# A change to a kernel

A Trainium2 kernel in Tile. Each change is traced through the code before it is run; then its result is given, and at the end why.

## The inputs

From the reference program:

~~~python
D_MODEL = 1024
BATCH = 1
SEQ = 512
DEPTH = 2
DEC_BATCH = 8
DEC_SEQ = 8
PAST_LEN = 4096
PAGE_SIZE = 128
MIX_W = D_MODEL
ATTN_W = MIX_W // 2
HEAD_DIM = 64
N_HEADS = ATTN_W // HEAD_DIM
N_KV_HEADS = 2
GROUP = N_HEADS // N_KV_HEADS
KV_W = N_KV_HEADS * HEAD_DIM
LRU_W = MIX_W - ATTN_W
N_LRU_BLOCKS = 8
LRU_BLOCK = LRU_W // N_LRU_BLOCKS
CONV_WIDTH = 4
RG_C = 8.0
WINDOW = 128
Q_BLOCK = 128
D_FF = ((8 * D_MODEL // 3 + 127) // 128) * 128
N_MOD = 9
FFN_RES = 0.5
IN_COLS = ATTN_W + 2 * KV_W + 2 * LRU_W
SPLITS = (ATTN_W, ATTN_W + KV_W, ATTN_W + 2 * KV_W, ATTN_W + 2 * KV_W + LRU_W)
RMS_EPS = 1e-6
NEG_INF = -1e30
kernel_name = 'hymba_rglru_swa_sink_alibi_macaron_adaln_step'
_drawn_inputs = setup_inputs
def setup_inputs(seed: int = 0) -> dict:
    key = jax.random.key(seed)
    ks = list(jax.random.split(key, 40))
    def nrm(shape, scale):
        return jax.random.normal(ks.pop(), shape, jnp.float32) * scale
    u = jax.random.uniform(ks.pop(), (DEPTH, LRU_W), jnp.float32, minval=0.9, maxval=0.999)
    a_base = u ** (1.0 / RG_C)
    lru_lambda = jnp.log(a_base) - jnp.log1p(-a_base)
    return {
        'x_prompt': nrm((BATCH, SEQ, D_MODEL), 1.0),
        'x_sample': nrm((DEC_BATCH, DEC_SEQ, D_MODEL), 1.0),
        'cache_k': nrm((DEPTH, DEC_BATCH, WINDOW, N_KV_HEADS, HEAD_DIM), 1.0),
        'cache_v': nrm((DEPTH, DEC_BATCH, WINDOW, N_KV_HEADS, HEAD_DIM), 1.0),
        'state_conv': nrm((DEPTH, DEC_BATCH, CONV_WIDTH - 1, LRU_W), 1.0),
        'state_lru': nrm((DEPTH, DEC_BATCH, LRU_W), 0.5),
        'c_prompt': nrm((BATCH, D_MODEL), 1.0),
        'c_sample': nrm((DEC_BATCH, D_MODEL), 1.0),
        'w_ada': nrm((DEPTH, D_MODEL, N_MOD * D_MODEL), 0.02),
        'b_ada': nrm((DEPTH, N_MOD * D_MODEL), 0.02),
        'w1_gate': nrm((DEPTH, D_MODEL, D_FF), D_MODEL ** -0.5),
        'w1_up': nrm((DEPTH, D_MODEL, D_FF), D_MODEL ** -0.5),
        'w1_down': nrm((DEPTH, D_FF, D_MODEL), D_FF ** -0.5),
        'w_in': nrm((DEPTH, D_MODEL, IN_COLS), D_MODEL ** -0.5),
        'q_gain': 1.0 + nrm((DEPTH, HEAD_DIM), 0.05),
        'k_gain': 1.0 + nrm((DEPTH, HEAD_DIM), 0.05),
        'sinks': nrm((DEPTH, N_HEADS), 0.5),
        'conv_w': nrm((DEPTH, CONV_WIDTH, LRU_W), CONV_WIDTH ** -0.5),
        'conv_b': nrm((DEPTH, LRU_W), 0.02),
        'w_rg': nrm((DEPTH, N_LRU_BLOCKS, LRU_BLOCK, LRU_BLOCK), LRU_BLOCK ** -0.5),
        'b_rg': nrm((DEPTH, LRU_W), 0.02),
        'w_ig': nrm((DEPTH, N_LRU_BLOCKS, LRU_BLOCK, LRU_BLOCK), LRU_BLOCK ** -0.5),
        'b_ig': nrm((DEPTH, LRU_W), 0.02),
        'lru_lambda': lru_lambda,
        'beta_attn': 1.0 + nrm((DEPTH, ATTN_W), 0.05),
        'beta_lru': 1.0 + nrm((DEPTH, LRU_W), 0.05),
        'w_out': nrm((DEPTH, MIX_W, D_MODEL), MIX_W ** -0.5),
        'w2_gate': nrm((DEPTH, D_MODEL, D_FF), D_MODEL ** -0.5),
        'w2_up': nrm((DEPTH, D_MODEL, D_FF), D_MODEL ** -0.5),
        'w2_down': nrm((DEPTH, D_FF, D_MODEL), D_FF ** -0.5),
    }
def setup_inputs(seed=0):
    import zlib
    import numpy as np
    out = dict(_drawn_inputs(seed))
    spreads = {}
    factors = {'q_gain': 4.65,
     'b_rg': 8.0,
     'b_ig': 7.903,
     'beta_attn': 2.945,
     'beta_lru': 3.219,
     'sinks': 3.888}
    for name, (base, spread) in spreads.items():
        noise = np.random.default_rng([zlib.crc32(name.encode()), seed]).standard_normal(out[name].shape)
        drawn = base * np.exp(spread * noise) if base else spread * noise
        out[name] = __import__('jax').numpy.asarray(drawn.astype(out[name].dtype))
    for name, factor in factors.items():
        out[name] = (out[name] * factor).astype(out[name].dtype)
    return out
~~~

## The kernel

This version passes the check below. Parts that the changes do not touch are left out, as marked.

~~~python
from contextlib import ExitStack
import numpy as np
import concourse.bass as bass
import concourse.bacc as bacc
import concourse.tile as tile
from concourse import mybir
from concourse.bass_utils import run_bass_kernel_spmd
from concourse.masks import make_identity
F32 = mybir.dt.float32
F32R = mybir.dt.float32r
I32 = mybir.dt.int32
AF = mybir.ActivationFunctionType
# ... lines 13 to 15 left out
P = 128
D = 1024
KT = D // P
SEQ = 512
DEPTH = 2
# ... lines 21 to 23 left out
NT = NS + SEQ
HALF = NT // 2
# ... lines 26 to 35 left out
HD = 64
NH = 8
NKV = 2
G = 4
W = 128
LW = 512
LC = LW // P
QB = SEQ // W
CW = 4
EPS = 1e-6
NSEQ = 1 + NB
NEG = -1e33
MAGIC = 0x5F3759DF
SLOT = 608
STEPS = (1, 4)
PEND = ((1, 3), 0)
MA1 = (0, 2)
CF = (19, 2, 2, 1, 1, 2, 1, 1, 0, 3, 2, 0, 1, 1, 0, 0, 1, 0, 2, 1, 0, 0, 1, 1, 1, 1, 1, 0, 0, 1, 1, 0, 1, 1, 1, 0, 1, 0, 2, 0, 0, 3, 1, 0, 0, 1, 2, 0)
WCUT = (2, 2)
HEAD = 2
HOLDW = True
E1, E2, E3 = True, ((2, 4), (0, 2), (0, 1), ()), 6
GATE0 = 0
SCAN = 22
# ... lines 60 to 66 stand in the diff
TURN = (0, 1)
ATC = (0, 0)
QMUL = (0, 1, 0, 1)
# ... lines 70 to 77 stand in the diff
    i = np.arange(W)[:, None]
    j = np.arange(2 * W)[None, :]
    d = W + i - j
    prompt = np.where((d >= 0) & (d <= W), -d, NEG).astype(np.float32)
    rows = np.arange(P)
    b4, g, t = rows // 32, rows // 8 % 4, rows % 8
    sample = np.full((2, P, W + NS), NEG, np.float32)
    j = np.arange(W)[None, :]
# ... lines 86 to 88 left out
    slopes = np.zeros((P, NKV + G), np.float32)
    slopes[:, NKV:] = np.where(g[:, None] == np.arange(G), 0.0, NEG)
# ... lines 91 to 94 left out
    for kv in range(NKV):
        slopes[:, kv] = [-slope(kv * G + x) for x in g]
    qscale = np.zeros((P, G), np.float32)
    for kv in range(NKV):
        for x in range(G):
            qscale[kv * HD:(kv + 1) * HD, x] = HD ** -0.5 / slope(kv * G + x)
    return prompt, sample, slopes, qscale
class Norm:
    def __init__(self, net, srcs, width, out, pooled=()):
        self.net, self.srcs, self.width, self.out, self.mm, self.pooled = net, srcs, width, out, net.mm, pooled
    def add(self, i, bank=None):
        net, nc = self.net, self.net.nc
        if i == 0:
            self.acc = net.t("acc", [P, HALF])
            nc.scalar.activation(self.acc, self.srcs[0], AF.Square)
            return
        sq = net.t("sq", [P, HALF]) if bank is None else bank[:, :HALF]
        nc.scalar.activation(sq, self.srcs[i], AF.Square)
        r = (nc.gpsimd if i in self.pooled else nc.vector).tensor_tensor(self.acc, self.acc, sq, ALU.add)
        return None if i in self.pooled else r
    def reduce(self):
        net, nc, q = self.net, self.net.nc, 96
# ... lines 117 to 125 stand in the diff
            nc.scalar.mul(dg[:q, :], net.ident[:q, :q], y[:, c:c + 1])
            self.dgs.append(dg)
    def finish(self):
        net, q = self.net, 96
        for c, dg in enumerate(self.dgs):
            self.mm(self.rep[:, c * q:(c + 1) * q], net.ones[:q, :], dg[:q, :], start=True, stop=True)
        self.out(self.rep)
class Net:
    def __init__(self, tc, ctx, I, O):
        self.tc, self.nc, self.I, self.O = tc, tc.nc, I, O
# ... lines 136 to 143 left out
    BUFS = {"t": 14, "u": 12, "P": 4, "pT": 3, "raw": 4, "wh": 4, "wl": 4, "hn": 4, "sq": 2, "acc": 2, "nt": 3, "mod": 2,
            "tiny": 8, "blk": 1, "diag": 3, "kv0": 1, "pack": 1, "sm": 16, "qs": 1}
    BANKS = {"mm": 3, "sc": 2, "tp": 1, "pv": 1, "nrm": 1}
    def t(self, tag, shape, dt=F32):
        self.n += 1
        return self.sp.tile(shape, dt, tag=tag, name=f"{tag}_{self.n}", bufs=self.BUFS[tag])
    def slot(self, shape, dt=F32, tag="t"):
        n = 1
        for s in shape[1:]:
            n *= s
        tl = self.t(tag, [P, {"t": SLOT, "u": NT}.get(tag, 512)], dt)
        v = tl[:shape[0], :n]
        if len(shape) == 3:
            v = v.rearrange("p (a b) -> p a b", b=shape[2])
        return v
    def ps(self, tag="mm"):
        self.n += 1
        return self.pp.tile([P, 512], F32, tag=tag, name=f"ps_{tag}_{self.n}", bufs=self.BANKS[tag])
    def const(self, name, shape, dt=F32):
        return self.cp.tile(shape, dt, name=name, tag=name)
# ... lines 164 to 176 left out
    def copy(self, out, in_):
        self.flip ^= 1
        if self.flip:
            self.nc.vector.tensor_copy(out, in_)
        else:
            self.nc.scalar.copy(out, in_)
    def split(self, hi, lo, src, pool=False):
        a = self.nc.scalar.copy(hi, src)
        b = (self.nc.gpsimd if pool else self.nc.vector).tensor_tensor(lo, src, hi.bitcast(F32), ALU.subtract)
# ... lines 186 to 190 left out
    def mm3(self, out, ws, xs, pin=False, mid=None):
        n = len(ws)
        mm = self.mm if pin else self.nc.tensor.matmul
        for k, ((wh, wl), (xh, xl)) in enumerate(zip(ws, xs)):
# ... lines 195 to 203 left out
    def open_w(self, srcs):
        ws = []
        for tag, src in zip("ttur", srcs):
# ... lines 207 to 209 left out
            for kh in range(2):
                hi, lo = [raw[:, kh, i] if tag == "r" else self.slot([P, 4, P], F32R, tag) for i in range(2)]
                self.split(hi, lo, src[:, 4 * kh:4 * kh + 4, :], True)
# ... lines 213 to 236 left out
    def setup(self):
        nc, I = self.nc, self.I
# ... lines 239 to 243 left out
        nc.sync.dma_start(crow[0:1, :D], I["c_prompt"])
        nc.sync.dma_start(crow[1:NSEQ, :D], I["c_sample"])
# ... lines 246 to 251 left out
        pst = self.ps("tp")
        for k in range(KT):
            src = sc if k < 4 else sc2
            self.tr(pst[:, k * 32:k * 32 + NSEQ], src[:NSEQ, (k % 4) * P:(k % 4 + 1) * P],
                                self.ident[:NSEQ, :NSEQ])
        nc.vector.tensor_copy(self.cT[:, :, :NSEQ], pst[:, :256].rearrange("p (k s) -> p k s", s=32)[:, :, :NSEQ])
        self.badaT = self.const("badaT", [P, DEPTH, 72])
        brow = self.slot([P, 256])
        nc.scalar.dma_start(brow[:72, :].rearrange("r (l c) -> r l c", c=P), I["b_ada"].rearrange("l (r c) -> r l c", c=P))
        pb = self.ps("tp")
        for l in range(DEPTH):
            self.tr(pb[:, l * 72:(l + 1) * 72], brow[:72, l * P:(l + 1) * P], self.ident[:72, :72])
        nc.vector.tensor_copy(self.badaT, pb[:, :144].rearrange("p (l r) -> p l r", l=DEPTH))
    def first_load(self, l, q):
        out = []
        for s in range(2):
            c0 = s * D + q * 256
            pieces = []
            for k, n in [(0, KT)] if q in (0, 3) else [(k, 2) for k in range(0, KT, 2)]:
                raw = self.t("raw", [P, 2048]).rearrange("p (k c) -> p k c", c=256) if n == KT else \
                    self.slot([P, 2, 256], tag="tu"[s])
                self.nc.sync.dma_start(raw, self.I["w_ada"][l].rearrange("(k p) f -> p k f", p=P)[:, k:k + n, c0:c0 + 256])
# ... lines 274 to 276 left out
    def ada_first(self, l, loads):
        nc = self.nc
        mod = self.mods[l]
        for q, raws in enumerate(loads):
# ... lines 281 to 289 left out
            tp = self.ps("tp")
            self.tr(tp[:, :P], ev[:, :P], self.ident)
            out = mod[:, :16, :].rearrange("p (a r) s -> p a r s", a=2)[:, :, 2 * q:2 * q + 2, :]
            nc.vector.tensor_tensor(
                out, tp[:, :P].rearrange("p (a r s) -> p a r s", a=2, s=32)[:, :, :, :NSEQ],
                self.badaT[:, l, :16].rearrange("p (a r) -> p a r", a=2)[:, :, 2 * q:2 * q + 2].unsqueeze(3)
                .to_broadcast([P, 2, 2, NSEQ]), ALU.add)
            sc = mod[:, 8 + 2 * q:10 + 2 * q, :]
            nc.vector.tensor_scalar(sc, sc, 1.0, None, ALU.add)
            yield
    def load_x(self):
        nc, I = self.nc, self.I
        self.xT = self.const("xT", [P, KT, NT])
        self.ss = self.t("tiny", [P, 16])[:, :5]
        nc.gpsimd.memset(self.ss, 1.0)
        for t in range(5):
            rows, col = (NS, 0) if t == 0 else (P, NS + (t - 1) * P)
            xr = self.t("wl", [P, D]) if t == 0 else self.t("hn", [P, 4, NT]).rearrange("p a b -> p (a b)")[:, :D]
            src = I["x_sample"].rearrange("b t d -> (b t) d") if t == 0 else I["x_prompt"][0, (t - 1) * P:t * P, :]
            nc.sync.dma_start(xr[:rows, :], src)
            sq = self.t("wh", [P, D])
            nc.scalar.activation(sq[:rows, :], xr[:rows, :], AF.Square, accum_out=self.ss[:rows, t:t + 1])
            for kh in range(2):
                pt = self.ps(("mm", "sc")[kh])
                for k in range(4):
                    self.tr(pt[:, k * P:k * P + rows], xr[:rows, (kh * 4 + k) * P:(kh * 4 + k + 1) * P],
                                        self.ident[:rows, :rows])
                self.copy(self.xT[:, kh * 4:kh * 4 + 4, col:col + rows],
# ... lines 318 to 326 stand in the diff
            if t % 2:
                nc.scalar.mul(dg[:r, :r], self.ident[:r, :r], y[:r, t:t + 1])
            else:
                nc.vector.tensor_scalar(dg[:r, :r], self.ident[:r, :r], y[:r, t:t + 1], None, ALU.mult)
            for h in range(2):
                c0, c1 = max(COLS[t], h * HALF), min(COLS[t] + r, (h + 1) * HALF)
                if c0 < c1:
                    self.mm(reps[h][:, c0 - h * HALF:c1 - h * HALF], self.ones[:r, :], dg[:r, c0 - COLS[t]:c1 - COLS[t]],
                            start=True, stop=True)
        self.reps = []
        for ps in reps:
            self.reps.append(self.t("sq", [P, HALF]))
            nc.scalar.copy(self.reps[-1], ps[:, :HALF])
    def params(self):
        nc, I = self.nc, self.I
        R = self.slot([P, SLOT])[:NR, :LW]
        nc.gpsimd.memset(R, 0.0)
        q = nc.sync
        for r, nm in ((R_CB, "conv_b"), (R_BR, "b_rg"), (R_BI, "b_ig"), (R_LAM, "lru_lambda"), (R_BL, "beta_lru")):
            q.dma_start(R[r:r + DEPTH, :], I[nm])
        q.dma_start(R[R_CW:R_CW + 8, :], I["conv_w"].rearrange("l t w -> (l t) w"))
        q.dma_start(R[R_SL:R_SL + 2 * NB, :], I["state_lru"].rearrange("l b w -> (l b) w"))
        q.dma_start(R[R_SC:R_SC + 6 * NB, :], I["state_conv"].rearrange("l b t w -> (l b t) w"))
        for kv in range(NKV):
# ... lines 351 to 356 stand in the diff
            nc.tensor.transpose(ptp[:, c * NR:(c + 1) * NR], R[:, c * P:(c + 1) * P], self.ident[:NR, :NR])
        nc.vector.tensor_copy(self.PT, ptp[:, :LC * NR].rearrange("p (c r) -> p c r", r=NR))
        lam = self.PT[:, :, R_LAM:R_LAM + DEPTH]
        def c8(name):
            return self.const(name, [P, LC, DEPTH])
        y, s, s2, acc, mx = c8("sy"), c8("ss"), c8("ss2"), c8("sacc"), c8("smx")
        nc.vector.scalar_tensor_tensor(y, lam, -1.0, lam, ALU.mult, ALU.min)
        nc.scalar.activation(y, y, AF.Exp)
# ... lines 365 to 379 left out
        self.hb = self.const("hb", [P, LC, 2, DEPTH])
        nc.vector.tensor_scalar(self.hb.rearrange("p c g l -> p c (g l)"), self.PT[:, :, R_BR:R_BR + 4], 0.5, None, ALU.mult)
        qs = self.const("qscale", [P, G])
        q.dma_start(qs, I["t_qscale"])
        self.qg = self.const("qg", [P, DEPTH, G])
        self.kg = self.const("kg", [P, DEPTH, HD])
        self.sk = self.const("sk", [P, DEPTH, NH])
        self.sks = self.const("sks", [P, DEPTH, NKV])
        q.dma_start(self.kg, I["k_gain"].rearrange("l d -> (l d)").unsqueeze(0).to_broadcast([P, DEPTH * HD]))
        q.dma_start(self.sk, I["sinks"].rearrange("l h -> (l h)").unsqueeze(0).to_broadcast([P, DEPTH * NH]))
        for l in range(DEPTH):
            nc.vector.tensor_scalar(self.qg[:, l, :], qs, self.PT[:, 0, R_QG + l:R_QG + l + 1], None, ALU.mult)
        self.skp = self.const("skp", [P, DEPTH, 2, 4])
        for l in range(DEPTH):
            nc.gpsimd.tensor_copy(self.skp[:, l].rearrange("p x (k j) -> p x k j", j=2),
                                  self.sk[:, l, :].rearrange("p (k x j) -> p x k j", k=NKV, j=2))
        nc.gpsimd.tensor_scalar(self.skp, self.skp, -1.0, None, ALU.mult)
        sel = self.const("sel", [P, NKV + G])
        q.dma_start(sel, I["t_slopes"])
        self.sl = sel[:, :NKV]
        tmp = self.const("sel2", [P, DEPTH * NKV, G])
        nc.vector.tensor_tensor(tmp, self.sk.rearrange("p l (k g) -> p (l k) g", g=G),
                                sel[:, NKV:].unsqueeze(1).to_broadcast([P, DEPTH * NKV, G]), ALU.add)
# ... lines 403 to 405 left out
        q.dma_start(self.ndp, I["t_prompt"])
        self.nds = self.const("nds", [P, 2, W + NS])
        q.dma_start(self.nds, I["t_sample"].rearrange("q p c -> p q c"))
    def ada_steps(self, l, first=0):
        nc = self.nc
        if first == 0:
            self.mods[l] = self.t("mod", [P, 72, NSEQ])
        mod = self.mods[l]
        for cg in range(first, 5):
# ... lines 415 to 417 left out
            for k in range(KT):
                raw = self.t("raw", [P, 2048])
                nc.sync.dma_start(raw[:, :4 * n], self.I["w_ada"][l, k * P:(k + 1) * P, cg * 2048:cg * 2048 + 4 * n])
# ... lines 421 to 428 left out
            tp = self.ps("tp")
            for i in range(nt):
                nc.tensor.transpose(tp[:, i * P:(i + 1) * P], ev[:, i * P:(i + 1) * P], self.ident)
            k0, kn = cg * 16, 4 * nt
            nc.vector.tensor_tensor(
                mod[:, k0:k0 + kn, :].rearrange("p (j i) s -> p i j s", i=nt),
                tp[:, :nt * P].rearrange("p (i j s) -> p i j s", j=4, s=32)[:, :, :, :NSEQ],
                self.badaT[:, l, k0:k0 + kn].rearrange("p (j i) -> p i j", i=nt).unsqueeze(3).to_broadcast([P, nt, 4, NSEQ]),
                ALU.add)
            if cg in (0, 2, 3):
                a = mod[:, k0 + (0 if cg == 2 else 8):k0 + (8 if cg == 2 else 16), :]
                nc.vector.tensor_scalar(a, a, 1.0, None, ALU.add)
            else:
                a = mod[:, k0:k0 + 8, :]
                nc.vector.tensor_scalar(a, a, 0.5, None, ALU.mult)
            yield
    def ada(self, n):
        for _ in range(n):
# ... lines 447 to 465 stand in the diff
        return hi, lo
    def modulate(self, hn, h, mod, s0, rep, kb=4, ks=range(KT), pooled=(), banks=None):
        nc = self.nc
        hi, lo = hn
        c0 = h * HALF
        p0 = NS if h == 0 else 0
        turn = [0]
        def mid(k=None):
# ... lines 474 to 477 left out
        for k in ks:
            if h == 0 and k % kb == 0:
                t = mid()[:, :kb * NS].rearrange("p (k c) -> p k c", c=NS)
                nc.vector.tensor_tensor(t, self.xT[:, k:k + kb, :NS], rep[:, :NS].unsqueeze(1).to_broadcast([P, kb, NS]), ALU.mult)
                t4 = t.rearrange("p k (b i) -> p k b i", i=TS)
                for base, op in ((s0 + 8, ALU.mult), (s0, ALU.add)):
                    nc.vector.tensor_tensor(t4, t4, mod[:, base + k:base + k + kb, 1:].unsqueeze(3).to_broadcast([P, kb, NB, TS]), op)
                kk = k % 4
                self.split(hi[k // 4][:, kk:kk + kb, :NS], lo[k // 4][:, kk:kk + kb, :NS], t)
            t = mid(k)[:, p0:HALF]
            nc.vector.scalar_tensor_tensor(t, self.xT[:, k, c0 + p0:c0 + HALF], mod[:, s0 + 8 + k, 0:1], rep[:, p0:HALF],
                                           ALU.mult, ALU.mult)
# ... lines 490 to 498 stand in the diff
    def xparts(self, hn, c0, n):
        return [(hn[0][k // 4][:, k % 4, c0:c0 + n], hn[1][k // 4][:, k % 4, c0:c0 + n]) for k in range(KT)]
    def update(self, m, h, ps, mod, g0):
        nc = self.nc
        c0 = h * HALF
        p0 = NS if h == 0 else 0
        if h == 0:
            tmp = ps[:, :NS].rearrange("p (b i) -> p b i", i=TS)
            nc.vector.tensor_tensor(tmp, tmp, mod[:, g0 + m, 1:].unsqueeze(2).to_broadcast([P, NB, TS]), ALU.mult)
# ... lines 508 to 511 left out
        self.upd = nc.vector.scalar_tensor_tensor(xp, ps[:, p0:HALF], mod[:, g0 + m, 0:1], xp, ALU.mult, ALU.add)
    def wsplit(self, src, shape, pool=False):
        hi = self.t("wh", [P, 1024], F32R)
        lo = self.t("wl", [P, 1024], F32R)
        a, b = shape
# ... lines 517 to 519 left out
        for i in range(n):
            p = slice(i * a // n, (i + 1) * a // n)
            self.split(hi[:, p], lo[:, p], src[:, p], pool)
        return hi, lo
    def load_pair(self, l, ws, f0):
        raws = []
        for w in ws:
            raw = self.t("raw", [P, 2048]).rearrange("p (k c) -> p k c", c=256)
            self.nc.sync.dma_start(raw, self.I[w][l].rearrange("(k p) f -> p k f", p=P)[:, :, f0 * P:(f0 + 2) * P])
            raws.append(raw)
        return raws
    def ffn(self, l, ws, wd, s0, hn, pend, nxt, groups, ada_n, wo=None, open_next=None, start=None, raws=None, after=None):
        nc, I = self.nc, self.I
        g0, mod = s0 + 16, self.mods[l]
# ... lines 534 to 536 left out
        for gi, nf in enumerate(groups):
            hid = []
            for fp in range(nf // 2):
                hts = [(self.slot([P, NT], F32R), self.slot([P, NT], F32R, "u")) for _ in range(2)]
# ... lines 541 to 544 left out
                if pn >= PLAIN[l][s0 > 0]:
                    for bs in sums:
                        pass
                    self.pair(self.load_pair(l, ws, f0 + 2 * fp), bs, hts, ada_n[gi], pn == LATE[s0 > 0])
# ... lines 549 to 575 left out
                else:
# ... lines 577 to 584 left out
                    for q in raws[1]:
                        for n, (ps, (j, h, wi)) in enumerate(zip(pss, jobs)):
# ... lines 587 to 597 left out
            if l == gi == s0 == 0:
# ... lines 599 to 610 left out
            def down(m, h, tag):
                ps = heads.pop(0) if heads else None
                self.down_part(ps or self.ps(tag), h, units[m], hid, nf, slice(nf - 2 if ps else 0, nf), pin, (m, mod, g0))
            for c0 in range(0, D, 2 * nw):
                raw = self.t("raw", [P, 2048]).rearrange("p (k c) -> p k c", k=nf)
                nc.sync.dma_start(raw, I[wd][l].rearrange("(f p) c -> p f c", p=P)[:, f0:f0 + nf, c0:c0 + 2 * nw])
# ... lines 617 to 642 left out
    def sums(self, hn):
# ... lines 644 to 646 left out
        def new(hi, lo):
            hs, ls = [[self.slot([P, 2, HALF], F32R, tag) for _ in range(2)] for tag in (hi, lo)]
            return [(hs[k // 2][:, k % 2, :], ls[k // 2][:, k % 2, :]) for k in range(4)]
# ... lines 650 to 654 left out
        for k in range(4):
            a, b = self.t("nt", [P, HALF]), self.t("sq", [P, HALF])
            tt(dve, a, b12[k][1], b11[k][1], ALU.subtract)
            tt(dve, b, b12[k][0], b11[k][0], ALU.subtract)
# ... lines 659 to 661 left out
            tt(dve, a, b22[k][0], b, ALU.subtract)
# ... lines 663 to 665 left out
            tt(dve, b, b21[k][0], a, ALU.subtract)
# ... lines 667 to 669 left out
        for k in range(4):
            a, b = self.t("acc", [P, HALF]), self.t("acc", [P, HALF])
            tt(pool, a, b22[k][0], b12[k][0], ALU.subtract)
            tt(pool, b, b22[k][1], b12[k][1], ALU.subtract)
            tt(pool, a, a, b, ALU.add)
            self.split(*b12[k], a, T3POOL)
    def part(self, src):
# ... lines 677 to 683 left out
        self.split(hi, lo, src)
        return hi, lo
    def pair(self, raws, bs, hts, ada_n, late):
        gate = [self.slot([P, NT]) for _ in range(2)]
        up = [self.slot([P, NT], tag="u") for _ in range(2)]
# ... lines 689 to 701 left out
    def quad(self, order, raw, bs, out, gate=None, hts=None):
# ... lines 703 to 711 left out
        for x, y, op in ((a11, a21, ALU.subtract), (a21, a22, ALU.add), (1, a11, ALU.subtract), (a12, 2, ALU.subtract)):
# ... lines 713 to 717 left out
        def add(c, a, b):
            nc.vector.tensor_tensor(c, a, b, ALU.add)
        while left:
            n = left.pop(0)
            if n == 1:
                pa = self.ps("mm")
                prod(pa, self.part(a11), b1, True)
                nc.scalar.copy(c11, pa[:, :HALF])
# ... lines 726 to 729 left out
            elif n == 3:
                ps = self.ps("sc")
                prod(ps, self.part(s[3]), b3, True)
                if 5 in left:
                    nc.scalar.copy(c12, ps[:, :HALF])
# ... lines 735 to 739 left out
            elif n == 6:
                prod(pa, self.part(s[2]), t2, False)
                nc.scalar.copy(c21, pa[:, :HALF])
            elif n == 5:
                prod(pa, self.part(s[1]), t1, False)
                if 3 in left:
                    nc.scalar.copy(c12, pa[:, :HALF])
                    add(c22, c12, pe[:, :HALF])
                else:
                    nc.scalar.copy(c22, pa[:, :HALF])
                    add(c12, c12, c22)
                    add(c22, c22, pe[:, :HALF])
            else:
                prod(pe, self.part(a22), t4, False)
                add(c21, c21, pe[:, :HALF])
                for i, hs in ((0, slice(0, NT)), (1, slice(HALF, NT)), (1, slice(0, HALF))):
                    c = out[i][:, hs]
# ... lines 757 to 759 left out
                    nc.vector.tensor_tensor(c, c, gate[i][:, hs], ALU.mult)
                    self.parts = self.split(hts[i][0][:, hs], hts[i][1][:, hs], c)
# ... lines 762 to 771 left out
    def down_part(self, ps, h, u, hid, nf, fs, pin=False, up=None):
        hs = slice(h * HALF, (h + 1) * HALF)
        mm = self.mm if pin else self.nc.tensor.matmul
        for f in range(nf)[fs]:
            for n, (x, y) in enumerate(((0, 0), (0, 1), (1, 0))):
                mm(ps[:, :HALF], u[x][:, f, :], hid[f][y][:, hs], start=f + n == 0, stop=f == nf - 1 and n == 2)
        if up:
            self.update(up[0], h, ps, *up[1:])
    def down(self, m, h, u, hid, nf, mod, g0, tag="mm", pin=False):
        self.down_part(self.ps(tag), h, u, hid, nf, slice(0, nf), pin, (m, mod, g0))
    def win(self, l, c0):
        raw = self.t("raw", [P, 2048]).rearrange("p (k c) -> p k c", c=256)
        self.nc.sync.dma_start(raw, self.I["w_in"][l].rearrange("(k p) f -> p k f", p=P)[:, :, c0:c0 + 256])
        return raw
    def layer_loads(self, l):
        nc, I, O = self.nc, self.I, self.O
        self.blk = blk = self.t("blk", [P, LC, 2, P])
        nc.gpsimd.memset(blk, 0.0)
        for gi, nm in enumerate(("w_rg", "w_ig")):
            for par in range(2):
                nc.sync.dma_start(blk[par * 64:par * 64 + 64, :, gi, par * 64:par * 64 + 64],
                                  I[nm][l].rearrange("(c two) i o -> two i c o", two=2)[par])
        for nm, o in (("cache_k", O[6]), ("cache_v", O[7])):
            nc.sync.dma_start(o[l, :, :W - TS], I[nm][l, :, TS:])
    def mixer(self, l, mod, hn, pend, nxt, wo, open_next):
        nc, I, O = self.nc, self.I, self.O
        PT = self.PT
# ... lines 799 to 801 left out
        for c in range(LC):
# ... lines 803 to 805 left out
            nc.gpsimd.tensor_copy(xp[:, :88].rearrange("p (b t) -> p b t", t=11)[:, :, :3],
                                  PT[:, c, R_SC + 24 * l:R_SC + 24 * l + 24].rearrange("p (b t) -> p b t", t=3))
        def done(c, h, ps):
            xp = xps[c]
            if h == 0:
                nc.scalar.copy(xp[:, :88].rearrange("p (b t) -> p b t", t=11)[:, :, 3:],
                               ps[:, :NS].rearrange("p (b t) -> p b t", t=TS))
                nc.scalar.copy(xp[:, 91:91 + HALF - NS], ps[:, NS:HALF])
                return
            nc.scalar.copy(xp[:, 91 + HALF - NS:603], ps[:, :HALF])
# ... lines 816 to 820 left out
        st = {"l": l, "mod": mod, "hn": hn, "xs": xs, "pack": pack, "xcs": xcs, "nxt": nxt, "open_next": open_next}
        fill = self.stream(st)
        def f(n=1):
            for _ in range(n):
# ... lines 825 to 827 left out
        f(next(quanta))
        caches = self.t("raw", [P, 2048]).rearrange("p (a b c) -> p a b c", a=2, c=P)
        for n, nm in enumerate(("cache_k", "cache_v")):
            nc.sync.dma_start(caches[:, n], I[nm][l].rearrange("b w k d -> w b (k d)"))
        kT = st["kT"] = self.slot([P, NT], tag="u")
        qT = [self.slot([P, NT], tag="u") for _ in range(G)]
        qs = self.t("qs", [P, 256])
        def keys(t):
# ... lines 836 to 842 stand in the diff
            for g in range(G):
                self.tr(tp[:, g * P:g * P + r], st["qtok"][t][:r, g * P:(g + 1) * P], self.ident[:r, :r])
            for g in range(G):
                if t == 0:
                    o = qs.rearrange("p (b g i) -> p g b i", g=G, i=TS)[:, g]
                    i = tp[:, g * P:g * P + r].rearrange("p (b i) -> p b i", i=TS)
                else:
                    o, i = qT[g][:, COLS[t]:COLS[t] + r], tp[:, g * P:g * P + r]
                if t and QMUL[g]:
                    nc.vector.tensor_scalar(o, i, self.qg[:, l, g:g + 1], None, ALU.mult)
                else:
                    nc.scalar.mul(o, i, self.qg[:, l, g:g + 1])
        def cache_keys(bq):
            tp = self.ps("tp")
            for b in range(4):
                self.tr(tp[:, b * P:(b + 1) * P], caches[:, 0, bq * 4 + b, :], self.ident)
            st["ckT"] = self.slot([P, 4, P], tag="pT")
            nc.scalar.copy(st["ckT"], tp.rearrange("p (b c) -> p b c", c=P))
        na = [self.merge(qT, h, [PT[:, g, R_BA + l:R_BA + l + 1] for g in range(G)], st.setdefault("al", [])) for h in range(2)]
        st["na"], st["at"] = na, qT
        def squares(h):
            if h == 0:
                st["al"] += [(self.slot([P, NT], F32R, "u"), self.slot([P, NT], F32R)) for _ in range(G)]
# ... lines 866 to 868 left out
        chains = [self.sample_chain(l, bq, kv, qs, kT, st, caches, qT) for bq in range(2) for kv in range(NKV)]
        chains += [self.prompt_chain(l, n, gp, qT, kT, st["vt"], qT) for n in range(QB) for gp in range(2)]
# ... lines 871 to 875 left out
        for i in range(len(chains) + 1):
# ... lines 877 to 883 left out
            if i:
                for _ in chains[i - 1]:
# ... lines 886 to 891 left out
    def pack_out(self, l, pack):
        nc, O = self.nc, self.O
        tp = self.ps("tp")
        for c in range(LC):
            self.tr(tp[:36, c * P:(c + 1) * P], pack[:, c, :], self.ident)
        st = self.slot([36, 512], tag="pT")
        nc.vector.tensor_copy(st, tp[:36, :])
# ... lines 899 to 902 left out
    def stream(self, st):
        nc, I, O, PT = self.nc, self.I, self.O, self.PT
        l, mod, hn, xs = st["l"], st["mod"], st["hn"], st["xs"]
# ... lines 906 to 908 left out
        def tile(w, t, out):
            ps = self.ps()
            xt = self.xparts(hn, COLS[t], P)
# ... lines 912 to 917 left out
            out(ps, t, ROWS[t])
            yield
        st["kt"], st["vt"], st["qtok"] = [], [], {}
        ss = self.t("tiny", [P, 16])
        nc.gpsimd.memset(ss, 1.0)
        def kv(ps, t, r):
            if t == 0:
                c = self.t("kv0", [P, 2, P])
                kt, vt = c[:, 0, :], c[:, 1, :]
            else:
                if t == 1:
                    st["kv"] = [self.slot([P, 4, P], tag="u") for _ in range(2)]
                kt, vt = [x[:, t - 1, :] for x in st["kv"]]
            st["vt"].append(vt)
            st["kt"].append(kt)
            (nc.vector.tensor_copy if KVC[0] else nc.scalar.copy)(kt[:r, :], ps[:r, :P])
            (nc.vector.tensor_copy if KVC[1] else nc.scalar.copy)(vt[:r, :], ps[:r, P:256])
# ... lines 935 to 949 stand in the diff
            def out(ps, t, r):
                if ch == 0:
                    st["qtok"][t] = self.slot([P, 512], tag="u")
                qt = st["qtok"][t][:r, :]
                nc.scalar.copy(qt.rearrange("p (g k d) -> p g k d", k=NKV, d=HD)[:, :, ch, :],
                               ps[:r, :256].rearrange("p (g d) -> p g d", d=HD))
# ... lines 956 to 963 stand in the diff
        self.avs = []
        gates = iter([g for c in range(LC) for g in (self.lru_gates(l, c, st["xcs"][c]),) * 2])
        wkv, wq0 = cols(2), cols(0)
        wq1 = cols(1)
        order = [(wkv, t, kv) for t in range(5)]
        order += [(w, t, q(c)) for c, w, t in ((0, wq0, 0), (0, wq0, 1), (1, wq1, 0), (1, wq1, 1), (0, wq0, 2), (0, wq0, 3),
                                               (0, wq0, 4), (1, wq1, 2), (1, wq1, 3), (1, wq1, 4))]
        n = 0
        for w, t, out in order:
            for _ in tile(w, t, out):
# ... lines 974 to 979 left out
            if n == SCAN:
                hss = self.lru_scan(l, self.avs)
                for c in range(LC):
                    nc.gpsimd.tensor_copy(st["pack"][:, c, 27:35], hss[c][:, 7:NS:TS])
                    nc.gpsimd.tensor_copy(st["pack"][:, c, 35:36], hss[c][:, NT - 1:NT])
# ... lines 985 to 989 left out
        for u in range(2):
            raw = self.t("raw", [P, 2048]).rearrange("p (k c) -> p k c", c=512)
            nc.sync.dma_start(raw, I["w_out"][l, LW:, :].rearrange("(c p) n -> p c n", p=P)[:, :, u * 512:(u + 1) * 512])
# ... lines 993 to 996 left out
        ml = [(self.slot([P, NT], F32R), self.slot([P, NT], F32R)) for _ in range(LC)]
        nl = [self.merge(hss, h, [PT[:, c, R_BL + l:R_BL + l + 1] for c in range(LC)], ml) for h in range(2)]
        lru = []
        for h in range(2):
            hs = slice(h * HALF, (h + 1) * HALF)
            for c in range(LC):
                ps = self.ps()
                wt = wts[c]
                for k in range(KT):
                    if k == 4:
                        yield
                    self.prod(ps[:, :HALF], (wt[0][:, k, :], wt[1][:, k, :]), xs[h][k], k == 0, k == KT - 1)
                g = ps[:, :HALF]
                t = self.t("nt", [P, HALF])
# ... lines 1011 to 1019 stand in the diff
            self.submit(nl[h])
        raws = []
        for u in range(2):
            raw = self.t("raw", [P, 2048]).rearrange("p (k c) -> p k c", c=512)
            for kv in range(NKV):
                nc.sync.dma_start(raw[kv * HD:(kv + 1) * HD],
                                  I["w_out"][l, kv * 256:(kv + 1) * 256, u * 512:(u + 1) * 512].rearrange("(g d) n -> d g n", d=HD))
            raws.append(raw)
        attn = []
        for h in range(2):
            self.flush(nl[h])
            for m in range(KT):
                self.down(m, h, lru[m], ml, LC, mod, 40, pin=True)
# ... lines 1033 to 1037 left out
        for h in range(2):
            self.flush(st["na"][h])
            for m in range(KT):
                self.down(m, h, attn[m], ma, G, mod, 40, ("mm", "sc")[m % 2], True)
# ... lines 1042 to 1060 left out
    def row_sums(self, x, rows, nh, out):
        nc = self.nc
        sq = self.slot([P, 512], tag="P")[:rows, :nh * HD]
        nc.scalar.activation(sq, x, AF.Square)
        nc.vector.tensor_reduce(out, sq.rearrange("p (h d) -> p h d", d=HD), AX.X, ALU.add)
    def merge(self, srcs, h, betas, parts):
        nc = self.nc
        hs = slice(h * HALF, (h + 1) * HALF)
        def out(rep):
            for i, (s, b, (hi, lo)) in enumerate(zip(srcs, betas, parts)):
                t = self.t("nt", [P, HALF])
                nc.vector.scalar_tensor_tensor(t, s[:, hs], b, rep[:, :HALF], ALU.mult, ALU.mult)
                self.split(hi[:, hs], lo[:, hs], t, i in MERGEP)
        return Norm(self, [s[:, hs] for s in srcs], 512, out)
    def soft(self, l, rows_ps, pts, nd, scales, sinks, nh):
        nc = self.nc
        nm, es, dn = [self.t("sm", [P, 8])[:, :nh] for _ in range(3)]
        for i, (ps, p) in enumerate(zip(rows_ps, pts)):
            nc.vector.tensor_tensor_reduce(out=p, in0=ps, in1=nd, scale=scales[i], scalar=sinks[:, i:i + 1],
                                           op0=ALU.add, op1=ALU.min, accum_out=nm[:, i:i + 1])
        nc.vector.tensor_tensor(es, nm, sinks, ALU.subtract)
        for i, p in enumerate(pts):
            nc.scalar.activation(p, p, AF.Exp, bias=nm[:, i:i + 1], scale=-1.0, accum_out=dn[:, i:i + 1])
# ... lines 1084 to 1086 left out
        for i, p in enumerate(pts):
            if SMUL[i]:
                nc.scalar.mul(p, p, dn[:, i:i + 1])
            else:
                nc.vector.tensor_scalar(p, p, dn[:, i:i + 1], None, ALU.mult)
    def prompt_chain(self, l, n, gp, qT, kT, vts, at):
# ... lines 1093 to 1096 left out
        prs = [slice(kv * HD, (kv + 1) * HD) for kv in range(NKV)]
        sc = [self.ps("sc") for _ in prs]
        pt = [self.slot([P, 512], tag="P") for _ in prs]
        for j in range(2):
            for pr, s in zip(prs, sc):
                self.mm(s[:, j * 256:j * 256 + nk * W], qT[gp * 2 + j][pr, c0:c0 + W], kT[pr, k0:k0 + nk * W], start=True, stop=True)
        scs, pts = [[x[kv][:, j * 256:j * 256 + nk * W] for kv in range(NKV) for j in range(2)] for x in (sc, pt)]
        for kv in range(NKV):
            self.soft(l, scs[2 * kv:2 * kv + 2], pts[2 * kv:2 * kv + 2], self.ndp[:, (2 - nk) * W:],
                      [-slope(kv * G + gp * 2 + j) for j in range(2)], self.skp[:, l, gp, 2 * kv:2 * kv + 2], 2)
        yield
        pTs = []
        def turn(kt):
            tp = self.ps("tp")
            for g in range(G):
                self.tr(tp[:, g * W:(g + 1) * W], pts[g][:, kt * W:(kt + 1) * W], self.ident)
            pTs.append(self.slot([P, 512], tag="pT"))
            if TURN[kt]:
                nc.vector.tensor_copy(pTs[-1], tp)
            else:
                nc.scalar.copy(pTs[-1], tp)
# ... lines 1118 to 1122 left out
        for kt in range(nk):
            if kt:
                yield
            for kv, pr in enumerate(prs):
                self.mm(pv[pr, :256], vts[n + 1 - (nk - 1) + kt][:, pr], pTs[kt][:, kv * 256:(kv + 1) * 256],
                        start=(kt == 0), stop=(kt == nk - 1))
        for j in range(2):
            (nc.vector.tensor_copy if ATC[j] else nc.scalar.copy)(at[gp * 2 + j][:, c0:c0 + W], pv[:, j * W:(j + 1) * W])
    def sample_chain(self, l, bq, kv, qs, kT, st, caches, at):
        nc = self.nc
        NK = W + NS
        pr = slice(kv * HD, (kv + 1) * HD)
        ckT, vt = st["ckT"], st["vt"][0]
        sc = self.ps("sc")
        for b in range(4):
            self.mm(sc[32 * b:32 * b + 32, :W], qs[pr, (bq * 4 + b) * 32:(bq * 4 + b + 1) * 32],
                    ckT[pr, b, :], start=True, stop=True, tile_position=(kv * HD, 32 * b))
        self.mm(sc[:, W:NK], qs[pr, bq * P:(bq + 1) * P], kT[pr, :NS], start=True, stop=True)
        p = self.slot([P, NK], tag="P")
        self.soft(l, [sc[:, :NK]], [p], self.nds[:, bq, :], [self.sl[:, kv:kv + 1]], self.sks[:, l, kv:kv + 1], 1)
        yield
        tp = self.ps("tp")
        self.tr(tp[:, :P], p[:, :W], self.ident)
        self.tr(tp[:NS, P:2 * P], p[:, W:], self.ident)
        pT = self.slot([P, 256], tag="pT")
        nc.vector.tensor_copy(pT[:, :P], tp[:, :P])
        nc.scalar.copy(pT[:NS, P:], tp[:NS, P:2 * P])
        yield
        pv = self.ps("pv")
        self.mm(pv[pr, :P], vt[:NS, pr], pT[:NS, P:], start=True, stop=False, skip_group_check=True)
# ... lines 1153 to 1155 left out
        for g in range(G):
            self.copy(at[g][pr, bq * 32:bq * 32 + 32].rearrange("p (b i) -> p b i", i=TS),
                      pv[pr, :P].rearrange("p (b g i) -> p g b i", g=G, i=TS)[:, g])
    def lru_conv(self, l, c, xp):
        nc = self.nc
        def col(r):
            return self.PT[:, c, r:r + 1]
        y = self.slot([P, SLOT])
        nc.scalar.activation(y[:, :600], xp[:, :600], AF.Identity, bias=col(R_CB + l), scale=col(R_CW + 4 * l))
        for tap in (1, 2):
            nc.vector.scalar_tensor_tensor(y[:, :600], xp[:, tap:tap + 600], col(R_CW + 4 * l + tap), y[:, :600], ALU.mult, ALU.add)
# ... lines 1167 to 1169 left out
        nc.vector.scalar_tensor_tensor(xc[:, :NS].rearrange("p (b t) -> p b t", t=TS), v3(xp[:, :88])[:, :, 3:], col(R_CW + 4 * l + 3),
                                       v3(y[:, :88])[:, :, :8], ALU.mult, ALU.add)
        nc.vector.scalar_tensor_tensor(xc[:, NS:], xp[:, 91:603], col(R_CW + 4 * l + 3), y[:, 88:600], ALU.mult, ALU.add)
        return xc
    def lru_gates(self, l, c, xc):
        nc = self.nc
        tr, ti = self.slot([P, NT]), self.slot([P, NT])
        for h in range(2):
            hs = slice(h * HALF, (h + 1) * HALF)
            for gi, tl in ((0, tr), (1, ti)):
                ps = self.ps("sc" if h else "nrm" if gi else "tp")
                self.mm(ps[:, :HALF], self.blk[:, c, gi, :], xc[:, hs], start=True, stop=True)
                nc.scalar.activation(tl[:, hs], ps[:, :HALF], AF.Tanh, bias=self.hb[:, c, gi, l:l + 1], scale=0.5)
# ... lines 1183 to 1187 left out
        nc.scalar.activation(T, tr, AF.Tanh, bias=s2, scale=s2)
        self.lastexp = nc.scalar.activation(tr, tr, AF.Exp, bias=s4, scale=s4).ins.name
# ... lines 1190 to 1195 left out
    def lru_scan(self, l, avs):
# ... lines 1197 to 1203 left out
        hss = []
        for c, (a, v, g) in enumerate(avs):
            nc.gpsimd.tensor_tensor(v, v, g, ALU.mult)
            h0 = self.t("tiny", [P, 16])[:, :NB]
            nc.vector.tensor_tensor(h0, a[:, 0:NS:TS], self.PT[:, c, R_SL + NB * l:R_SL + NB * l + NB], ALU.mult)
# ... lines 1209 to 1211 left out
            hss.append(g)
        return hss
    def store_y(self):
# ... lines 1215 to 1218 left out
        st = {}
        def one(m, h):
            if m % 4 == 0:
                st["ps"] = [self.ps(tag) for tag in ("tp", "pv", "nrm")]
                st["row"] = [self.slot([P, 512], tag="P") for _ in range(3)]
            for (c0, n, dst), ps, row in zip(pieces[h], st["ps"], st["row"]):
                nc.tensor.transpose(ps[:n, (m % 4) * P:(m % 4 + 1) * P], self.xT[:, m, c0:c0 + n], self.ident)
                if m % 4 == 3:
                    self.copy(row[:n, :], ps[:n, :])
                    nc.sync.dma_start(dst[:, (m - 3) * P:(m + 1) * P], row[:n, :])
# ... lines 1229 to 1235 left out
    def run(self):
        nc = self.nc
        self.mods = [self.t("mod", [P, 72, NSEQ]), None]
# ... lines 1239 to 1253 left out
        def opened():
            for q in range(4):
                for h in range(2):
                    self.modulate(hn, h, self.mods[0], 0, self.reps[h], 2, range(2 * q, 2 * q + 2))
# ... lines 1258 to 1260 left out
        def into(l, s0):
# ... lines 1262 to 1308 left out
~~~

## The check

Each version is built for the chip and then run in the instruction-level simulator with its race detector on. The run must end, and the outputs must be finite and agree with the reference within bounds. A version can fail by a data race, a semaphore race, a deadlock, NaN or inf, wrong values, a read of memory that it has not written, or a refusal by the build. The simulator fills memory that was never written with NaN and refuses most reads of bytes that still belong to an earlier tile. Tile gives a tile its slot at its first write; tiles of one tag take their slots in the order in which the code first writes them, while other ready work may be reordered; a deadlock over slots is found when the kernel is built. The race detector takes semaphore waits and drains, with what follows from them, as order. Queue order serves between TensorE's matmuls and transposes, except in the row-tile case below; on another engine it does not order a compute instruction's write after an earlier compute instruction's read, whatever the distance. It also counts as data races, when nothing orders them, two engines on one PSUM bank and 32-partition quadrant, reads included; two matmuls from different row tiles of one tiling mode into one bank and quadrant; and two Pool instructions in which different Q7 cores both read or both write the same 16 partitions, the cores being counted from each operand's start partition. A wait on an engine's compute instruction covers its earlier compute instructions. Most reads of SBUF or PSUM bytes last written under another tensor's name are refused, padding included.

## Change 1, to the kernel above

~~~diff
--- before.py
+++ after.py
@@ -60,7 +60,7 @@
 LAG = 2
 ROWS = [NS] + [P] * QB
 COLS = [0] + [NS + n * W for n in range(QB)]
-POOLK = ((2, 5, 7), (6, 7), (1, 6))
+POOLK = ((1, 3, 5, 7),) * 3
 ACCP = ((), (), ())
 MERGEP = (0, 1, 2)
 SMUL = (0, 1)
@@ -70,8 +70,8 @@
 KVC = (0, 1)
 GELU_C = 0.7978845608028654
 GELU_A = (0.044715 * GELU_C) ** 0.5
-R_CW, R_CB, R_BR, R_BI, R_LAM, R_BL, R_SL, R_SC, R_BA, R_QG = 0, 8, 10, 12, 14, 16, 18, 34, 82, 84
-NR = 86
+R_CW, R_CB, R_BR, R_BI, R_LAM, R_BL, R_SL, R_SC, R_BA, R_QG, R_KG = 0, 8, 10, 12, 14, 16, 18, 34, 82, 84, 86
+NR = 88
 def slope(h):
     return 2.0 ** (-8.0 * (h + 1) / NH)
 def dist_tables():
@@ -117,9 +117,7 @@
         self.rep = net.ps("nrm")
         for c in range(3):
             self.mm(self.rep[:q, HALF + c:HALF + c + 1], self.acc[:, c * q:(c + 1) * q], net.ones[:, 0:1], start=True, stop=True)
-        var = net.t("tiny", [P, 16])
-        nc.vector.tensor_scalar(var[:q, :3], self.rep[:q, HALF:HALF + 3], 1.0 / self.width, EPS, ALU.mult, ALU.add)
-        y = net.newton(var[:q, :3], (q, 3))
+        y = net.newton(self.rep[:q, HALF:HALF + 3], self.width, (q, 3), self.rep[:, HALF + 4:])
         self.dgs = []
         for c in range(3):
             dg = net.t("diag", [P, P])[:, :q]
@@ -318,9 +316,8 @@
                           pt.rearrange("p (k c) -> p k c", c=P)[:, :, :rows])
     def first_norm(self):
         nc = self.nc
-        nc.vector.tensor_scalar(self.ss, self.ss, 1.0 / D, EPS, ALU.mult, ALU.add)
-        y = self.newton(self.ss, (P, 5))
         reps = [self.ps(tag) for tag in ("tp", "nrm")]
+        y = self.newton(self.ss, D, (P, 5), reps[1][:, HALF:])
         for t in range(5):
             r = ROWS[t]
             dg = self.t("diag", [P, P])
@@ -351,6 +348,7 @@
             q.dma_start(R[R_BA:R_BA + DEPTH, :].rearrange("p (g k d) -> p g k d", k=NKV, d=HD)[:, :, kv, :],
                         I["beta_attn"].rearrange("p (k g d) -> p k g d", g=G, d=HD)[:, kv])
             q.dma_start(R[R_QG:R_QG + DEPTH, kv * HD:(kv + 1) * HD], I["q_gain"])
+            q.dma_start(R[R_KG:R_KG + DEPTH, kv * HD:(kv + 1) * HD], I["k_gain"])
         self.PT = self.const("PT", [P, LC, NR])
         ptp = self.ps("tp")
         for c in range(LC):
@@ -447,19 +445,20 @@
             if next(self.adaq, "end") == "end":
                 return
             self.adan += 1
-    def newton(self, var, shape):
-        nc = self.nc
-        y = self.t("tiny", [P, 16])
-        t = self.t("tiny", [P, 16])
+    def newton(self, src, width, shape, bank, keep=False):
+        nc = self.nc
         r, c = shape
-        y, t = y[:r, :c], t[:r, :c]
-        nc.vector.tensor_scalar(t.bitcast(I32), var.bitcast(I32), 1, None, ALU.logical_shift_right)
-        nc.vector.tensor_scalar(y.bitcast(I32), t.bitcast(I32), -1, MAGIC, ALU.mult, ALU.add)
-        for _ in range(3):
-            nc.vector.tensor_tensor(t, y, y, ALU.mult)
-            nc.vector.scalar_tensor_tensor(t, t, -0.5, var, ALU.mult, ALU.mult)
-            nc.vector.scalar_tensor_tensor(y, t, 1.5, y, ALU.add, ALU.mult)
-        return y
+        y = bank[:r, :c]
+        var, t = [self.t("tiny", [P, 16])[:r, :c] for _ in range(2)]
+        out = y if keep else self.t("tiny", [P, 16])[:r, :c]
+        nc.vector.tensor_scalar(var, src, 1.0 / width, EPS, ALU.mult, ALU.add)
+        nc.vector.tensor_scalar(y.bitcast(I32), var.bitcast(I32), 1, None, ALU.logical_shift_right)
+        nc.vector.tensor_scalar(y.bitcast(I32), y.bitcast(I32), -1, MAGIC, ALU.mult, ALU.add)
+        for i in range(3):
+            nc.vector.tensor_tensor(t, y, var, ALU.mult)
+            nc.vector.scalar_tensor_tensor(t, t, -0.5, y, ALU.mult, ALU.mult)
+            nc.vector.scalar_tensor_tensor(out if i == 2 else y, t, 1.5, y, ALU.add, ALU.mult)
+        return out
     def new_hn(self):
         hi = [self.t("hn", [P, 4, NT], F32R) for _ in range(2)]
         lo = [self.t("hn", [P, 4, NT], F32R) for _ in range(2)]
@@ -490,9 +489,8 @@
             hk = hi[k // 4][:, k % 4, c0 + p0:c0 + HALF]
             lk = lo[k // 4][:, k % 4, c0 + p0:c0 + HALF]
             if k in pooled:
-                nc.scalar.activation(t, t, AF.Identity, bias=mod[:, s0 + k, 0:1])
-                nc.scalar.copy(hk, t)
-                nc.gpsimd.tensor_tensor(lk, t, hk.bitcast(F32), ALU.subtract)
+                nc.scalar.activation(hk, t, AF.Identity, bias=mod[:, s0 + k, 0:1])
+                nc.gpsimd.scalar_tensor_tensor(lk, t, mod[:, s0 + k, 0:1], hk.bitcast(F32), ALU.add, ALU.subtract)
             else:
                 nc.scalar.activation(hk, t, AF.Identity, bias=mod[:, s0 + k, 0:1])
                 nc.vector.scalar_tensor_tensor(lk, t, mod[:, s0 + k, 0:1], hk.bitcast(F32), ALU.add, ALU.subtract)
@@ -836,7 +834,7 @@
             r = ROWS[t]
             tp = self.ps("tp")
             self.tr(tp[:, :r], st["kt"][t][:r, :], self.ident[:r, :r])
-            nc.scalar.copy(kT[:, COLS[t]:COLS[t] + r], tp[:, :r])
+            nc.scalar.mul(kT[:, COLS[t]:COLS[t] + r], tp[:, :r], PT[:, 0, R_KG + l:R_KG + l + 1])
         def queries(t):
             r = ROWS[t]
             tp = self.ps("tp")
@@ -935,15 +933,15 @@
             self.row_sums(kt[:r, :], r, NKV, ss[:r, 2 * t:2 * t + 2])
             if t < 4:
                 return
-            nc.vector.tensor_scalar(ss[:, :10], ss[:, :10], 1.0 / HD, EPS, ALU.mult, ALU.add)
-            y = self.newton(ss[:, :10], (P, 10))
+            y = self.newton(ss[:, :10], HD, (P, 10), ps[:, 256:], True)
             for t in range(5):
-                r = ROWS[t]
-                for h in range(NKV):
-                    k = st["kt"][t][:r, h * HD:(h + 1) * HD]
-                    nc.vector.scalar_tensor_tensor(k, k, y[:r, 2 * t + h:2 * t + h + 1], self.kg[:r, l, :], ALU.mult, ALU.mult)
+                k = st["kt"][t][:ROWS[t], :].rearrange("p (k d) -> p k d", d=HD)
+                nc.vector.tensor_tensor(k, k, y[:ROWS[t], 2 * t:2 * t + 2].unsqueeze(2).to_broadcast([ROWS[t], NKV, HD]), ALU.mult)
             for t, o in ((0, O[6:8]), (4, O[2:4])):
-                for dst, src in zip(o, (st["kt"][t], st["vt"][t])):
+                kout = self.t("diag", [P, P])
+                nc.gpsimd.tensor_tensor(kout.rearrange("p (k d) -> p k d", d=HD), st["kt"][t].rearrange("p (k d) -> p k d", d=HD),
+                                        self.kg[:, l:l + 1, :].to_broadcast([P, NKV, HD]), ALU.mult)
+                for dst, src in zip(o, (kout, st["vt"][t])):
                     dst = dst[l, :, W - TS:].rearrange("b t k d -> b t (k d)") if t == 0 else dst[l, 0].rearrange("t k d -> t (k d)")
                     nc.sync.dma_start(dst, src[:ROWS[t], :])
         def q(ch):
@@ -956,8 +954,7 @@
                 if ch:
                     sm = self.t("tiny", [P, 16])[:r, :NH]
                     self.row_sums(qt, r, NH, sm)
-                    nc.vector.tensor_scalar(sm, sm, 1.0 / HD, EPS, ALU.mult, ALU.add)
-                    y = self.newton(sm, (r, NH))
+                    y = self.newton(sm, HD, (r, NH), ps[:, 256:], True)
                     q3 = qt.rearrange("p (h d) -> p h d", d=HD)
                     nc.vector.tensor_tensor(q3, q3, y.unsqueeze(2).to_broadcast([r, NH, HD]), ALU.mult)
             return out
@@ -1011,9 +1008,9 @@
                 nc.scalar.activation(t, g, AF.Square, scale=GELU_A)
                 nc.vector.scalar_tensor_tensor(t, t, GELU_C, g, ALU.add, ALU.mult)
                 nc.scalar.activation(t, t, AF.Tanh)
-                nc.vector.scalar_tensor_tensor(t, t, 1.0, g, ALU.add, ALU.mult)
-                nc.vector.scalar_tensor_tensor(hss[c][:, hs], t, 0.5, hss[c][:, hs], ALU.mult, ALU.mult)
-                nl[h].add(c)
+                nc.vector.scalar_tensor_tensor(g, t, 1.0, g, ALU.add, ALU.mult)
+                nc.vector.scalar_tensor_tensor(hss[c][:, hs], g, 0.5, hss[c][:, hs], ALU.mult, ALU.mult)
+                nl[h].add(c, ps)
                 if h:
                     lru += units(raws[c // 2], c % 2)
                 yield
~~~

### Trace

1. The diff, in order:
 - `POOLK` widens the set of k tiles whose low part goes to Pool.
 - `R_KG`, `NR = 88`: two more rows in `R` and two more columns per chunk in `PT`.
 - `Norm.reduce`: `newton` takes `self.rep` columns 288..290 and works in the "nrm" bank from column 292.
 - `first_norm`: allocates `reps` earlier and works in `reps[1][:, HALF:]`.
 - `params`: two DMAs of `k_gain` into `R`.
 - `newton`: y lives in PSUM; var, t and possibly out use tag "tiny".
 - `modulate`: the pooled branch becomes one Pool `scalar_tensor_tensor`.
 - `keys`: `scalar.mul` by `PT[:, 0, R_KG + l]`.
 - `kv`: norm factors from PSUM `ps[:, 256:]`; `kout`, tag "diag", written on Pool and stored by DMA.
 - `q(ch)`: factors in `ps[:, 256:]`.
 - GELU: the product goes back into PSUM `g`, and `nl[h].add(c, ps)` squares into that bank.

2. `R_KG`. `R` is memset over `[:NR, :LW]`, now 88 rows, and rows 86 and 87 get `k_gain` at columns kv*64..kv*64+63. The transposes write `ptp[:, c * NR:(c + 1) * NR]`, so the last ends at column 352, inside 512. `PT[:, 0, 86 + l]` on partition kv*64+d is therefore k_gain[l, d]. That is what kT needs, since its partition is kv*64+d after the transpose. Rows 0 to 85 keep their places.

3. `newton`, legality. Could Vector take two PSUM inputs, the second of which would read as zeros? First line: `src` in PSUM or SBUF to SBUF `var`. The shift goes from SBUF to PSUM as a 4-byte dtype; the `-1, MAGIC` step is PSUM to PSUM with one input. `tensor_tensor(t, y, var)` has only y in PSUM. `scalar_tensor_tensor(t, t, -0.5, y)` has t in SBUF and y in PSUM. The last has t in SBUF and y in PSUM. One PSUM input each, and writes are 4 bytes wide, as the Trainium skill's PSUM page asks.
 The algebra is -0.5*y*var*y, then (t+1.5)*y, the same iteration. At i = 0 and 1 the result is y; at i = 2 it is `out`. Three trips, as before.

4. Banks. In `reduce` the three matmuls land in columns 288, 289, 290 and `src` reads exactly these. y occupies 292..294 on 96 partitions, with no overlap. `finish` then writes columns 0..287 with `start=True`, which clears bits and leaves data; y is by then dead because `out` is in SBUF for `keep=False`. In `first_norm` y is at 288..292 of the "nrm" bank, while the matmuls use columns below 288. Accesses by TensorE and Vector to one tile's bank are ordered by Tile within the tensor.

5. `kv` factors: `ps` is the projection's "mm" bank. K and V occupy columns 0..255, y takes 256..265. At t = 4, r = 128 and `ss[:, :10]` was memset to 1 beforehand, so rows 64..127 of columns 0 and 1 hold 1. `y[:ROWS[t], 2 * t:2 * t + 2]` broadcast over 64 gives [ROWS[t], 2, 64], matching k. For t = 0 the multiplication touches 64 rows, in place; for t = 1..4 all 128.
 `q(ch)` is alike: eight columns at 256..263 over r rows, q3 in SBUF and y in PSUM.

6. `kout`, first trip, t = 0. `nc.gpsimd.tensor_tensor(kout.rearrange(...), st["kt"][t].rearrange(...), self.kg[:, l:l + 1, :]...)` has no row slice: it covers 128 partitions. Who wrote all 128 partitions of `st["kt"][0]`? For t = 0, `c = self.t("kv0", [P, 2, P])` and `kt = c[:, 0, :]`. The write is the copy `(kt[:r, :], ps[:r, :P])` with r = `ROWS[0]` = NS = 8*8 = 64. `STEP 5`'s multiplication writes only `[:ROWS[0]]` too. No memset of `c` stands in this function, which is printed from the allocation through the copies.
 So partitions 64..127 of the kt half of "kv0" are unwritten when Pool reads them.

7. Could an earlier tile have filled those rows? "kv0" has one buffer of its own tag and its only printed allocation is here. Even a prior tile in that slot would be another tile, whose bytes may not be read under this one. Could the narrower DMA hide it? `src[:ROWS[t], :]` stores only 64 rows, so the outputs would not carry the garbage, but the Pool instruction itself already reads it. The old code read `st["kt"][0]` only through `[:r]` and `[:ROWS[t], :]`, so the access is new. The second trip, t = 4, reads fully written rows.
 The read happens in layer 0 at the fifth kv tile and lies on every schedule.

8. `diag` for `kout`: [P, P], the shape of the other users, three buffers. Should `Norm` hold three dgs pending `finish`, `kout` waits for those matmuls; nothing printed makes those matmuls depend on `kout`, which only feeds DMAs. Part of the calling sequence is left out.

9. `modulate`, pooled: `hk` = t + shift on ScalarE, then Pool computes (t + shift) - hk, the same quantity the other branch forms. Is t ever PSUM, which Pool may not read? `mid` is left out, though it receives k; the old Pool instruction took the same t, with fewer k. Whether the `scalar_tensor_tensor` form is available on Pool the Trainium skill does not say.

10. `keys` and queries: kT = transposed k times gain on the partition, which equals the former gain along d; score inputs stay the same. Cached keys go through `cache_keys` unchanged. The stored output uses `kout`, k times gain, as before.

11. GELU: `(g, t, 1.0, g)` has t in SBUF, g in PSUM; then in0 = g, in1 = `hss` in SBUF. `nl[h].add(c, ps)` for c = 0 ignores the bank; for c = 1..3 ScalarE overwrites `ps[:, :288]` after Vector's read of g, ordered by Tile, and Vector adds it with one PSUM input. `ACCP`-style pooled sets are not passed in `merge`, so Pool never sees this bank.

12. Weighing: step 6 is certain on every schedule and needs no unseen line: Pool reads 64 partitions of `kv0` that nothing wrote. The memory holds NaN there, so a NaN report on the way is the neighbouring way to see it, but the cause is the unwritten read. Steps 8 and 9 leave lesser doubts about the build. The forecast is a refused read of unwritten memory.

Verdict before the run: it reads memory that it has not written, or goes out of bounds (chance of passing: 5 in 100).

### Result

The version was refused by the build.

~~~text
ValueError: I-5446: Engine Pool is invalid for TensorScalarPtr instruction. Must be DVE. A scalar_tensor_tensor runs only on the Vector engine (DVE), and the compiler refuses the program. Use nc.vector.scalar_tensor_tensor
  line 769, in steps: nxt[0].finish()
  line 130, in finish: self.out(self.rep)
  line 1263, in out: self.modulate(box["hn"], h, self.mods[l], s0, rep, pooled=POOLK[s0 // 24], banks=("tp", "pv"))
  line 493, in modulate: nc.gpsimd.scalar_tensor_tensor(lk, t, mod[:, s0 + k, 0:1], hk.bitcast(F32), ALU.add, ALU.subtract)
~~~

## Trying a fix

The build stops at the pooled branch of `modulate`, line 493: `nc.gpsimd.scalar_tensor_tensor` becomes a TensorScalarPtr instruction, which only the Vector engine may run. The change set it off by folding shift and subtraction into one Pool instruction; step 9 left that form open. A repair can form (t + shift) - hk from instructions that Pool has. Two `tensor_tensor` calls, the first adding a broadcast column of `mod`, keep `lk` on Pool and spare ScalarE the restored copy.

No other printed Pool line uses this form. The refusal hides step 6: at t = 0 the `kout` product reads 128 partitions of `st["kt"][0]`, of which only `ROWS[0]` = 64 were written. All three operands can take the row slice, since the store takes only those rows.

~~~diff
--- before.py
+++ after.py
@@ -491,5 +491,6 @@
             if k in pooled:
                 nc.scalar.activation(hk, t, AF.Identity, bias=mod[:, s0 + k, 0:1])
-                nc.gpsimd.scalar_tensor_tensor(lk, t, mod[:, s0 + k, 0:1], hk.bitcast(F32), ALU.add, ALU.subtract)
+                nc.gpsimd.tensor_tensor(t, t, mod[:, s0 + k, 0:1].to_broadcast([P, HALF - p0]), ALU.add)
+                nc.gpsimd.tensor_tensor(lk, t, hk.bitcast(F32), ALU.subtract)
             else:
                 nc.scalar.activation(hk, t, AF.Identity, bias=mod[:, s0 + k, 0:1])
@@ -940,6 +941,7 @@
             for t, o in ((0, O[6:8]), (4, O[2:4])):
                 kout = self.t("diag", [P, P])
-                nc.gpsimd.tensor_tensor(kout.rearrange("p (k d) -> p k d", d=HD), st["kt"][t].rearrange("p (k d) -> p k d", d=HD),
-                                        self.kg[:, l:l + 1, :].to_broadcast([P, NKV, HD]), ALU.mult)
+                nc.gpsimd.tensor_tensor(kout[:ROWS[t], :].rearrange("p (k d) -> p k d", d=HD),
+                                        st["kt"][t][:ROWS[t], :].rearrange("p (k d) -> p k d", d=HD),
+                                        self.kg[:ROWS[t], l:l + 1, :].to_broadcast([ROWS[t], NKV, HD]), ALU.mult)
                 for dst, src in zip(o, (kout, st["vt"][t])):
                     dst = dst[l, :, W - TS:].rearrange("b t k d -> b t (k d)") if t == 0 else dst[l, 0].rearrange("t k d -> t (k d)")
~~~

Both Pool instructions are plain `tensor_tensor`, already used on Pool here. The broadcast width is 224 for the first half and 288 for the second, matching t. The in-place add follows ScalarE's read of t under Tile's ordering. `kout` now touches only written rows. All Pool operands start at partition 0. Remaining risks are the left-out lines of `mid`, which likely give SBUF to a pooled k, and slots of "diag", "nt" and PSUM banks. A pass is likelier than not. Chance of passing: 73 in 100.

The patched version passed the check.

The pass confirms that the refusal is gone and that the patched program meets the check; it was not run on a chip. The patch cures the fault. It gives up the single Pool instruction for two and writes `t` in place, but keeps the saved ScalarE copy. The `kout` hunk was not tested alone, so its need is not proven by a run. The forecast's "likely" about `mid` guesses at left-out lines.

## Why change 1 failed

The deciding rule comes from the message: a `scalar_tensor_tensor` belongs to Vector alone. Before the change, ScalarE added the shift, so Pool needed just a two-tensor subtract.

For `kout` the rule is the check's: no read of memory that the version has not written. The old row slices kept to it.

On a chip. The build refuses this version, so no program exists and nothing reaches a chip.

On a chip. The build refuses this version, so no program exists and nothing reaches a chip.

The trace in hindsight. Step 9 met the failing line and left open whether Pool takes this form; step 12 then made it a "lesser doubt". The printed code gave a hint: apart from the new line, every printed `scalar_tensor_tensor` is on `nc.vector`, while Pool gets `tensor_tensor`, `tensor_scalar`, `tensor_copy` and `memset`. That suggests the limit without proving it.

Steps 6 and 7 hold on the printed lines: Pool would read rows 64 to 127 of `st["kt"][0]`, which no printed line writes. The patched version slices that read away. No run showed a refusal of it, because the build stopped first. Step 12 ranked it ahead of the build, although a build refusal precedes any simulated read.

Step 1 says that `POOLK` widens the set of k tiles. That holds for the counts, which rise from 3, 2 and 2 to 4 each, but not for the sets: k = 2 leaves the first one, and k = 6 leaves the second and the third. This has no part in the refusal.

To carry over. When a change moves an instruction to another engine or fuses two into one there, check that this engine accepts that instruction form before tracing its data: `scalar_tensor_tensor` is Vector only. Rank a build refusal ahead of any fault that only a run can show.
